# A change to a kernel

A Trainium2 kernel in Tile. Each change is traced through the code before it is run; then its result is given, and at the end why.

## The inputs

From the reference program:

~~~python
D_MODEL = 1024
BATCH = 1
SEQ = 256
DEPTH = 2
GRID_W = 64
CTX_LEN = 256
HEAD_DIM = 64
ATTN_WIDTH = D_MODEL // 2
RET_WIDTH = D_MODEL // 4
POOL_WIDTH = D_MODEL // 4
ATTN_Q_HEADS = ATTN_WIDTH // HEAD_DIM
ATTN_KV_HEADS = 2
ATTN_GROUP = ATTN_Q_HEADS // ATTN_KV_HEADS
KV_WIDTH = ATTN_KV_HEADS * HEAD_DIM
RET_HEADS = RET_WIDTH // HEAD_DIM
POOL_WINDOWS = (2, 4, 8, 16)
POOL_GROUP = POOL_WIDTH // len(POOL_WINDOWS)
MIX_WIDTH = ATTN_WIDTH + RET_WIDTH + POOL_WIDTH
IN_WIDTH = ATTN_WIDTH + 2 * KV_WIDTH + 4 * RET_WIDTH + POOL_WIDTH
Q_BLOCK = 128
RET_CHUNK = 128
ROPE_THETA = 10000.0
D_FF = ((8 * D_MODEL // 3 + 127) // 128) * 128
N_EXPERTS = 8
TOP_K = 2
N_DENSE = (DEPTH + 1) // 2
N_MOE = DEPTH // 2
NORM_EPS = 1e-6
kernel_name = 'hybrid_attn_retention_pool_moe_dit'
_drawn_inputs = setup_inputs
def setup_inputs(seed: int = 0) -> dict:
    key = jax.random.key(seed)
    ks = jax.random.split(key, 26)
    nrm = lambda k, shape, s: jax.random.normal(k, shape, jnp.float32) * s
    base_gamma = 1.0 - 2.0 ** (-5.0 - jnp.arange(RET_HEADS, dtype=jnp.float32))
    base_logit = jnp.log(base_gamma) - jnp.log1p(-base_gamma)
    return {
        'x': nrm(ks[0], (BATCH, SEQ, D_MODEL), 1.0),
        'c': nrm(ks[1], (BATCH, D_MODEL), 1.0),
        'ctx': nrm(ks[2], (BATCH, CTX_LEN, D_MODEL), 1.0),
        'c_ctx': nrm(ks[3], (D_MODEL,), 1.0),
        'w_mod': nrm(ks[4], (DEPTH, D_MODEL, 6 * D_MODEL), 0.5 * D_MODEL ** -0.5),
        'b_mod': nrm(ks[5], (DEPTH, 6 * D_MODEL), 0.02),
        'norm_pre_mix': 1.0 + nrm(ks[6], (DEPTH, D_MODEL), 0.05),
        'norm_post_mix': 1.0 + nrm(ks[7], (DEPTH, D_MODEL), 0.05),
        'norm_pre_ffn': 1.0 + nrm(ks[8], (DEPTH, D_MODEL), 0.05),
        'norm_post_ffn': 1.0 + nrm(ks[9], (DEPTH, D_MODEL), 0.05),
        'w_in': nrm(ks[10], (DEPTH, D_MODEL, IN_WIDTH), D_MODEL ** -0.5),
        'w_out': nrm(ks[11], (DEPTH, MIX_WIDTH, D_MODEL), MIX_WIDTH ** -0.5),
        'q_norm': 1.0 + nrm(ks[12], (DEPTH, HEAD_DIM), 0.05),
        'k_norm': 1.0 + nrm(ks[13], (DEPTH, HEAD_DIM), 0.05),
        'ret_decay_logit': jnp.broadcast_to(base_logit, (DEPTH, 2, RET_HEADS)) + nrm(ks[14], (DEPTH, 2, RET_HEADS), 0.1),
        'pool_w': nrm(ks[15], (DEPTH, len(POOL_WINDOWS), POOL_GROUP, POOL_GROUP), POOL_GROUP ** -0.5),
        'pool_scale': 1.0 + nrm(ks[16], (DEPTH, POOL_WIDTH), 0.05),
        'ffn_w1': nrm(ks[17], (N_DENSE, D_MODEL, D_FF), D_MODEL ** -0.5),
        'ffn_w3': nrm(ks[18], (N_DENSE, D_MODEL, D_FF), D_MODEL ** -0.5),
        'ffn_w2': nrm(ks[19], (N_DENSE, D_FF, D_MODEL), D_FF ** -0.5),
        'moe_router': nrm(ks[20], (N_MOE, D_MODEL, N_EXPERTS), D_MODEL ** -0.5),
        'moe_w1': nrm(ks[21], (N_MOE, N_EXPERTS, D_MODEL, D_FF), D_MODEL ** -0.5),
        'moe_w3': nrm(ks[22], (N_MOE, N_EXPERTS, D_MODEL, D_FF), D_MODEL ** -0.5),
        'moe_w2': nrm(ks[23], (N_MOE, N_EXPERTS, D_FF, D_MODEL), D_FF ** -0.5),
    }
def setup_inputs(seed=0):
    import zlib
    import numpy as np
    out = dict(_drawn_inputs(seed))
    spreads = {}
    factors = {'q_norm': 7.82, 'k_norm': 8.0}
    for name, (base, spread) in spreads.items():
        noise = np.random.default_rng([zlib.crc32(name.encode()), seed]).standard_normal(out[name].shape)
        drawn = base * np.exp(spread * noise) if base else spread * noise
        out[name] = __import__('jax').numpy.asarray(drawn.astype(out[name].dtype))
    for name, factor in factors.items():
        out[name] = (out[name] * factor).astype(out[name].dtype)
    return out
~~~

## The kernel

This version passes the check below. Parts that the changes do not touch are left out, as marked.

~~~python
import math
from contextlib import ExitStack
from itertools import chain
import numpy as np
import concourse.bass as bass
import concourse.tile as tile
from concourse import mybir
F32 = mybir.dt.float32
F32R = mybir.dt.float32r
I32 = mybir.dt.int32
AF = mybir.ActivationFunctionType
OP = mybir.AluOpType
DVE, ACT, PE = mybir.EngineType.DVE, mybir.EngineType.Activation, mybir.EngineType.PE
AX = mybir.AxisListType
PSUM = bass.MemoryType.PSUM
DRAM = bass.MemoryType.DRAM
D = 1024
KB = 8
SEQ = 256
FF = 2816
FB = 22
NE = 8
EPS = 1e-6
WINDOWS = (2, 4, 8, 16)
SLOTS = (128, 160, 128, 128, 128, 64, 64, 64)
RUNS = ((0,), (2,), (3,), (4,), (7,), (1, 6), (5,))
SCRATCH = 4096
RING2, RING3 = 3, 6
MA = 3
NFILL, SPL, FILLS = 2, 4, (1, 1)
SPIN0, SPIN1, SPIN2 = 15, 5, 2
LENT = {11: "few64"}
C_ID, C_TRI, C_IOTA, C_I8, C_CAP, C_COS, C_SIN, C_END = np.cumsum([0, 128, 128, 256, 8, 8, 128, 128]).tolist()
def shape_constants():
    c = np.zeros((128, C_END), np.float32)
    c[:, C_ID:C_ID + 128] = np.eye(128)
    c[:, C_TRI:C_TRI + 128] = np.triu(np.ones((128, 128)), 1)
    c[:, C_IOTA:C_IOTA + 256] = np.arange(256)
    c[:, C_I8:C_I8 + 8] = np.arange(8)
    c[:, C_CAP:C_CAP + 8] = SLOTS
    n = 16
    inv = (np.float32(10000.0) ** (-np.arange(n, dtype=np.float32) / n)).astype(np.float32)
    t = np.arange(SEQ)
    pos = np.stack([t // 64, t % 64], 1).astype(np.float32)
    ang = (pos[:, :, None] * inv).astype(np.float32).astype(np.float64)
    cos = np.stack([np.cos(ang), np.cos(ang)], 2).reshape(2, 128, 64)
    sin = np.stack([-np.sin(ang), np.sin(ang)], 2).reshape(2, 128, 64)
    for i in range(2):
        c[:, C_COS + 64 * i:C_COS + 64 * i + 64] = cos[i]
        c[:, C_SIN + 64 * i:C_SIN + 64 * i + 64] = sin[i]
    dist = (np.arange(384)[None, :] - 128 - np.arange(128)[:, None]).astype(np.float32)
    pool = np.zeros((4, SEQ, SEQ))
    for g, w in enumerate(WINDOWS):
        lo = np.clip(t - w // 2, 0, SEQ)
        hi = np.clip(t + w // 2, 0, SEQ)
        m = t[:, None]
        pool[g] = ((m >= lo) & (m < hi)) / (hi - lo) - (m == t)
    pool = pool.reshape(4, 2, 128, SEQ).transpose(2, 1, 0, 3).reshape(128, 2 * 4 * SEQ)
    return c, dist, np.ascontiguousarray(pool.astype(np.float32))
def finish(steps):
    for _ in steps:
        pass
def weave(main, side, ratio):
    due = 0.0
    for _ in main:
        due += ratio
        while due >= 1:
            due -= 1
            next(side, None)
class Net:
    def __init__(self, tc, I, out, dbg=None):
        self.tc, self.nc, self.I, self.out, self.dbg = tc, tc.nc, I, out, dbg or {}
    def dump(self, name, ap):
        if name in self.dbg:
            self.nc.gpsimd.dma_start(self.dbg[name], ap)
    def latest(self, *engines):
        done = self.nc.cur_bb.bb.instructions
        return [next(i for i in reversed(done) if i.engine == e) for e in engines]
    def behind(self, instructions):
        es = ExitStack()
        for i in instructions:
            es.enter_context(self.tc.issue_after(i))
        return es
    def mm(self):
        return self.ps.tile([128, 512], F32, name="mm", tag="mm", bufs=4)
    def at(self):
        return self.ps.tile([128, 512], F32, name="at", tag="at", bufs=self.nat)
    def md(self):
        return self.ps.tile([128, 512], F32, name="md", tag="md", bufs=1)
    def four(self):
        return [self.at(), self.at(), self.at(), self.md()]
    def s4(self, shape, name, dt=F32):
        return self.tmp.tile(shape, dt, name=name, tag="s4", bufs=5)
    def s2(self, shape, name, dt=F32):
        return self.tmp.tile(shape, dt, name=name, tag="s2", bufs=5)
    def junk(self):
        return self.tmp.tile([128, D], F32, name="junk", tag="junk", bufs=1)
    def features(self):
        return [self.tmp.tile([128, KB, 512], F32R, name=i, tag=i, bufs=1) for i in ("hh", "hl")]
    def rsqrt(self, y, x, pool, scale=1.0):
        v = self.nc.vector
        w = x.shape[-1]
        t = pool.tile([128, w], F32, name="rsq_t", tag="rsq_t", bufs=4)
        q = pool.tile([128, w], F32, name="rsq_q", tag="rsq_q", bufs=4)
        v.tensor_scalar(y.bitcast(I32), x.bitcast(I32), -0.5, float(0x5F3759DF), op0=OP.mult, op1=OP.add)
        v.tensor_mul(t, y, y)
        v.scalar_tensor_tensor(t, t, -3 / 16 * scale, x, op0=OP.mult, op1=OP.mult)
        v.scalar_tensor_tensor(y, t, 9 / 16 * scale, y, op0=OP.add, op1=OP.mult)
        v.tensor_mul(t, y, y)
        v.scalar_tensor_tensor(t, t, 64 / 9 / scale ** 2, x, op0=OP.mult, op1=OP.mult)
        v.scalar_tensor_tensor(q, t, -10 / 3, t, op0=OP.add, op1=OP.mult)
        v.scalar_tensor_tensor(y, q, 5.0, y, op0=OP.add, op1=OP.mult)
    def split(self, hi, lo, x):
        self.nc.scalar.activation(hi, x, AF.Copy)
        self.nc.vector.tensor_sub(lo, x, hi.bitcast(F32))
    def wload(self, src, a, n):
        tag = self.lent.pop(0) if self.lent else None
        if tag:
            t = self.work.tile([128, 2048], F32, name="w", tag=tag, bufs=MA if tag == "acts" else 1)
        else:
            r = self.rings[self.turn % len(self.rings)]
            self.turn += 1
            t = r.tile([128, 2048], F32, name="w", tag="w")
        self.nc.sync.dma_start(t, src)
        return t.rearrange("p (a n) -> p a n", a=a)
    def wsplit(self, x, place=None):
        a, n = x.shape[1], x.shape[2]
        if place is None:
            self.hturn += 1
            p = self.hls[self.hturn % len(self.hls)]
            place = [p.tile([128, 1024], F32R, name=i, tag=i) for i in ("wh", "wl")]
        h, l = place
        hv = h.rearrange("p (a n) -> p a n", a=a)
        lv = l.rearrange("p (a n) -> p a n", a=a)
        self.split(hv, lv, x)
        return hv, lv
    def block(self, src, n, k):
        return self.wload(src[k * n // 2048], 2048 // n, n)
    def units(self, src, n, back=False, pace=0, ahead=None, place=lambda k: None, order=None):
        a = 2048 // n
        for k in order or range(0, KB, a):
            w = ahead or self.block(src, n, k)
            ahead = None
            js = list(range(0, a, a // 2))
            if back and k + a == KB:
                js.reverse()
            for j in js:
                yield k + j, a // 2, self.wsplit(w[:, j:j + a // 2], place(k + j))
            self.fill(pace)
    def product(self, units, outs, op, tail):
        units = iter(units)
        total = KB
        done, held = 0, []
        first = True
        for k0, nk, w in units:
            if len(held) == 0 and total - done > tail * nk:
                for k in range(nk):
                    for t in outs:
                        op(outs[t], t, k0 + k, w[0][:, k], w[1][:, k], first, False)
                    first = False
                yield
# ... lines 162 to 164 left out
        n = sum(h[1] for h in held)
        for t in outs:
            i = 0
            for k0, nk, w in held:
                for k in range(nk):
                    i += 1
                    op(outs[t], t, k0 + k, w[0][:, k], w[1][:, k], first and i == 1, i == n)
            yield
    def mm3(self, out, a, b, start, stop):
        mm = self.nc.tensor.matmul
        mm(out, lhsT=a[0], rhs=b[0], start=start, stop=False)
        mm(out, lhsT=a[0], rhs=b[1], start=False, stop=False)
        mm(out, lhsT=a[1], rhs=b[0], start=False, stop=stop)
    def spin(self, p, n, w):
        for _ in range(n):
            self.nc.tensor.matmul(p[:, :w], lhsT=self.ident, rhs=self.cst[:, :w], start=True, stop=True)
    def setup(self):
        nc, tc, I = self.nc, self.tc, self.I
        k = self.const
        def con(shape, name, dt=F32):
            return k.tile(shape, dt, name=name)
        tmp_ = tc.tile_pool(name="tmp", bufs=1, reuse_waits="tile")
        tmp = tmp_.__enter__()
        cvec = tmp.tile([16, 128], F32, name="cvec")
# ... lines 189 to 195 left out
        rows = tmp.tile([52, 128], F32, name="rows")
# ... lines 197 to 207 left out
        cs = tmp.tile([16, 128], F32, name="cs")
# ... lines 209 to 231 left out
        self.gscr = self.scr.tile([2, 2, 2, D], F32, name="gscr")
    def decays(self):
        nc, I = self.nc, self.I
        con = lambda shape, name: self.const.tile(shape, F32, name=name)
# ... lines 236 to 238 left out
        na, u, s, s2, r_ = (tmp.tile([128, 16], F32, name=f"dec{i}", bufs=1) for i in range(5))
# ... lines 240 to 257 left out
    def source(self, i):
        src = self.I["x"] if i < 2 else self.I["ctx"]
        return src[(i % 2) * 128:(i % 2) * 128 + 128]
    def mod_group(self, l, g, ms=(), split=0):
        nc, I = self.nc, self.I
        tile_ = lambda name: self.tmp.tile([128, 512], F32, name=name, tag="mod", bufs=2)
# ... lines 264 to 307 left out
        def col(i, j0):
            dst = self.modc[l][i]
            nc.vector.tensor_copy(dst.rearrange("p m (j f) -> p f j m", j=2), tv[:, :, j0:j0 + 2, 0:2])
        def scale(i, gain):
            s = self.modc[l][i]
            f = self.fcol[:, gain:gain + 8]
            for m in range(2):
                nc.vector.scalar_tensor_tensor(s[:, m], s[:, m], 1.0, f, op0=OP.add, op1=OP.mult)
# ... lines 316 to 330 left out
    def fill(self, n=1):
        for _ in range(n):
            next(self.filler, None)
    def gate_tile(self, l, g, m):
        t = self.s4([128, D], "gate")
        s = self.gscr[l, g, m]
        self.nc.gpsimd.dma_start(t, bass.AP(tensor=s.tensor, offset=s.offset, ap=[[0, 128], [1, D]]))
        return t
    def rstd(self, src, junk, n=D):
        nc = self.nc
        w = len(src)
        ss = self.small.tile([128, w, 2], F32, name="ss", tag="ss", bufs=6)
        for i, pieces in enumerate(src):
            for j, x in enumerate(pieces):
                nc.scalar.activation(junk[i][:, :x.shape[-1]], x, AF.Square, accum_out=ss[:, i, j:j + 1])
        return self.scale(ss if len(src[0]) == 2 else ss[:, :, 0:1], n)
    def scale(self, ss, n, r=None):
        nc = self.nc
        w = ss.shape[1]
        ms = self.small.tile([128, w], F32, name="ms", tag="ms", bufs=6)
        if ss.shape[2] == 2:
            nc.vector.scalar_tensor_tensor(ms, ss[:, :, 0], n * EPS, ss[:, :, 1], op0=OP.add, op1=OP.add)
        else:
            nc.vector.tensor_scalar(ms, ss[:, :, 0], n * EPS, None, op0=OP.add)
        if r is None:
            r = self.small.tile([128, w], F32, name="rstd", tag="rstd", bufs=6)
        self.rsqrt(r, ms, self.small, n ** 0.5)
        return r
    def begin(self, xin, hh, hl, wq):
        nc, v = self.nc, self.nc.vector
        A, B = self.modc[0][:2]
# ... lines 362 to 367 left out
        for q in range(4):
# ... lines 369 to 390 left out
            for b, t in enumerate(tr):
# ... lines 392 to 396 left out
                for m in range(2):
# ... lines 398 to 400 left out
                    else:
                        v.tensor_scalar(h[:, c], t[:, c], A[:, m, k:k + 1], B[:, m, k:k + 1], op0=OP.mult, op1=OP.add)
                self.split(hh[:, k], hl[:, k], h)
            yield
    def table_tiles(self):
        T = lambda name, *shape: self.tmp.tile([128, *shape], F32, name=name)
        return ([T(f"gain{l}", 2, 64) for l in range(2)],
                [T(f"rope{l}", 2, 2, 2, 64) for l in range(2)],
                [T(name, 384) for name in ("dist", "rf", "rb")])
    def tables(self):
        nc, v, I = self.nc, self.nc.vector, self.I
# ... lines 412 to 423 left out
        for gain, rope in zip(self.gain, self.rope):
            v.tensor_scalar(gain[:, 0], gain[:, 0], 0.125, None, op0=OP.mult)
            for i in range(2):
                for t in range(2):
# ... lines 428 to 430 left out
                    for h in range(2):
                        v.tensor_mul(r5[:, :, h], sinv[:, t, :, h], g5[:, :, 1 - h])
        v.tensor_scalar(rf, dist, 0.0, None, op0=OP.max)
        v.tensor_scalar(rb, dist, -1.0, 0.0, op0=OP.mult, op1=OP.max)
    def prenorm(self, l, which, m, hh, hl):
        nc = self.nc
        A, B = self.modc[l][which], self.modc[l][which + 1]
# ... lines 438 to 443 left out
        for k0 in range(0, KB, 2):
# ... lines 445 to 451 left out
            for k in range(2):
# ... lines 453 to 455 left out
                else:
                    nc.vector.tensor_scalar(h[:, k], p[:, 256 * k:256 * k + 256], a, b, op0=OP.mult, op1=OP.add)
            self.split(hh[:, k0:k0 + 2, c], hl[:, k0:k0 + 2, c], h)
    def postnorm(self, l, which, tiles, src, g):
        nc = self.nc
# ... lines 461 to 472 left out
    def mixer(self, l, pool, xin=None):
        nc, I = self.nc, self.I
        v = nc.vector
        need = l == 0
        QT = (0, 1, 2, 3) if need else (0, 1)
        QN = 128 * len(QT)
        rate = 2 if need else 1
        hh, hl = self.features() if need else self.fh
        s4, s2 = self.s4, self.s2
        sl = lambda shape, name, dt=F32: pool.tile(shape, dt, name=name, tag="sl", bufs=4)
# ... lines 483 to 486 left out
        ahead = self.tc.tile_pool(name=f"early{l}", bufs=1, side="right", reuse_waits="tile")
        early = ahead.__enter__()
        def tok(cols, n, tiles, evac, ahead=None, tail=1):
            out = {t: self.mm() for t in tiles}
            def op(o, t, k, wh, wl, start, stop):
                s = slice(t * 128, t * 128 + 128)
                self.mm3(o[:, :n], (hh[:, k, s], hl[:, k, s]), (wh, wl), start, stop)
            yield from self.product(self.units(I["w_in"][l, cols // 256:(cols + n) // 256], n, pace=rate * 512 // n, ahead=ahead), out, op, tail)
            for t in tiles:
                evac(t, out[t])
        qk = {}
        def ev_q(t, p):
            if t not in qk:
                qk[t] = sl([128, 10, 64], "qk")
            nc.scalar.activation(qk[t][:, 0:8].rearrange("p h d -> p (h d)"), p, AF.Copy)
        vt = pool.tile([128, 4, 128], F32, name="vt")
        def ev_kv(t, p):
            if t not in qk:
                qk[t] = sl([128, 10, 64], "qk")
            nc.scalar.activation(qk[t][:, 8:10].rearrange("p h d -> p (h d)"), p[:, 0:128], AF.Copy)
            nc.scalar.activation(vt[:, t], p[:, 128:256], AF.Copy)
        qT = early.tile([128, 8, QN], F32R, name="qT")
        kT = early.tile([128, 2, 2, 512], F32R, name="kT")
        def prep(t):
# ... lines 511 to 515 left out
            ss = self.small.tile([128, 10], F32, name="qss", tag="qss")
            v.tensor_reduce(ss[:, :nh], sq[:, :nh], axis=AX.X, op=OP.add)
            v.tensor_scalar(ss[:, :nh], ss[:, :nh], 1.0 / 64, EPS, op0=OP.mult, op1=OP.add)
            r = self.small.tile([128, 10], F32, name="qr", tag="qr")
# ... lines 520 to 560 left out
        if xin is not None:
            more, self.filler = self.filler, iter(())
            ready = self.begin(xin, hh, hl, I["w_in"][l, 0:2])
            next(ready)
            load_tables = self.tables()
# ... lines 566 to 576 left out
        else:
            proj = tok(512, 256, (2, 3, 0, 1), ev_kv, self.ahead, KB)
            next(proj)
            next(proj)
            self.prenorm(l, 0, 0, hh, hl)
            finish(chain(proj, tok(0, 512, QT, ev_q)))
        self.dump(f"qT{l}", qT.bitcast(F32))
        self.dump(f"kT{l}", kT.bitcast(F32))
        mha, mla = (pool.tile([128, 4, QN], F32R, name=f"mixa{i}") for i in range(2))
        def attend():
# ... lines 587 to 589 left out
            for pr in range(4):
                kv = pr // 2
                pT = {}
                for h in (2 * pr, 2 * pr + 1):
# ... lines 594 to 596 left out
                    for t in QT:
# ... lines 598 to 603 left out
                        mx = self.small.tile([128, 1], F32, name="mx", tag="mx", bufs=4)
                        v.tensor_reduce(mx, sp[:, :n], axis=AX.X, op=OP.max, negate=True)
                        sm = self.small.tile([128, 1], F32, name="sm", tag="sm", bufs=4)
                        pe = s2([128, 512], "pe")
# ... lines 608 to 629 left out
        def project_qk():
            out = {b: self.mm() for b in range(4)}
            def op_qk(o, b, k, wh, wl, start, stop):
                n = QN if b < 2 else 512
                s = slice(b * 128, b * 128 + 128)
                self.mm3(o[:, :n], (wh[:, s], wl[:, s]), (hh[:, k, :n], hl[:, k, :n]), start, stop)
            yield from self.product(self.units(I["w_in"][l, 3:5], 512, pace=rate), out, op_qk, 1)
            qq, kk = self.features()
# ... lines 638 to 653 left out
        rv = sl([128, 4, 256], "rv")
        sg = sl([128, len(QT), 256], "sg")
        pp = sl([128, len(QT), 256], "pp")
        def ev_gp(t, p):
            nc.scalar.activation(sg[:, t], p[:, 0:256], AF.Copy)
            v.tensor_copy(pp[:, t], p[:, 256:512])
        def values():
            yield from tok(1280, 256, (0, 1, 2, 3), lambda t, p: nc.scalar.activation(rv[:, t], p[:, :256], AF.Copy))
            r3 = rv.rearrange("p t (h d) -> p (t h) d", d=64)
            mu = self.small.tile([128, 16], F32, name="mu", tag="mu", bufs=1)
            v.tensor_reduce(mu, r3, axis=AX.X, op=OP.add)
            v.tensor_scalar(mu, mu, 1.0 / 64, None, op0=OP.mult)
            v.tensor_tensor(r3, r3, mu[:, :, None].to_broadcast([128, 16, 64]), op=OP.subtract)
        def pool_tokens():
            band, ys = [], []
            for m in range(2):
                t = pool.tile([128, 4, 256], F32, name="band", tag="band", bufs=2)
                nc.sync.dma_start(t, I["band"][:, m * 1024:(m + 1) * 1024].rearrange("p (g t) -> p g t", g=4))
                band.append(t)
            wp = pool.tile([128, 2, 128], F32, name="wp")
# ... lines 674 to 695 left out
            mp.extend(pool.tile([128, 2, QN], F32R, name="mp", tag="band", bufs=2) for _ in range(2))
# ... lines 697 to 705 left out
        if need:
            res = self.es.enter_context(self.tc.tile_pool(name="res", bufs=1, side="right", reuse_waits="tile"))
            self.res_t = [res.tile([128, D], F32, name=f"res{i}") for i in range(2)]
            self.ctx_pool = self.tc.tile_pool(name="resc", bufs=1, side="right", reuse_waits="tile")
            res = self.ctx_pool.__enter__()
            self.res_t += [res.tile([128, D], F32, name=f"res{i}") for i in (2, 3)]
            for i in range(4):
                nc.gpsimd.dma_start(self.res_t[i], self.source(i))
        else:
            self.ctx_pool.__exit__(None, None, None)
            more = self.es.enter_context(self.tc.tile_pool(name="ring2", bufs=RING2, side="right", reuse_waits="tile"))
            self.rings = [self.ring] * 4 + [more] * RING2
            self.route = self.es.enter_context(self.tc.tile_pool(name="route", bufs=1, side="right", reuse_waits="tile"))
            self.router()
        def mixed(k, s):
            return (mha[:, k, s], mla[:, k, s]) if k < 4 else [t[:, k % 2, s] for t in (mr if k < 6 else mp)]
# ... lines 722 to 736 left out
        def retain():
            ro = sl([128, len(QT), 4, 64], "ro")
            pair = []
            for hd in range(4):
                dd = decay.pop(0)
                dx, dc = dd[:, 0], dd[:, 1]
                if hd < 3:
                    decay.append(decay_table(hd + 1))
                def win(d):
                    return bass.AP(tensor=d.tensor, offset=d.offset, ap=[list(d.ap[0]), [128, 2], [1, 256]])
                def scores(r, kt, q0, d):
                    sp = self.at()
                    for i, t in enumerate((kt + 1, kt)):
                        s = slice(t * 128, t * 128 + 128)
                        for j, q in enumerate((ret["qd"], ret["qz"])):
                            nc.tensor.matmul(sp[:, i * 256:i * 256 + 256], lhsT=ret["kp"][:, hd, s], rhs=q[:, hd, q0:q0 + 256],
                                             start=j == 0, stop=j == 1)
                    v.tensor_tensor(r, sp.rearrange("p (a q) -> p a q", a=2), win(d), op=OP.mult)
# ... lines 755 to 764 left out
                if hd % 2:
                    op = self.at()
                    for side in range(len(sides)):
                        n = len(sides[side])
                        for b in range(n):
                            for i, (h, x) in enumerate(pair):
# ... lines 771 to 782 left out
        def normed(p, ro, b):
            nq = len(QT)
            nt = nq * 2
            x = p[:, :QN].rearrange("p (t h d) -> p t h d", h=2, d=64)
# ... lines 787 to 789 left out
            var = self.small.tile([128, 8], F32, name="var", tag="var")
            v.tensor_reduce(var[:, :nt].rearrange("p (t h) -> p t h", h=2), sq[:, :nq], axis=AX.X, op=OP.add)
            v.tensor_scalar(var[:, :nt], var[:, :nt], 1.0 / 64, EPS, op0=OP.mult, op1=OP.add)
            rr = self.small.tile([128, 8], F32, name="rr", tag="rr")
# ... lines 794 to 805 left out
        order = (2, 3, 0, 1) if need else QT
        outs = {(t, i): self.mm() for t in order for i in range(1 if need else 2)}
        def op_out(o, to, k, wh, wl, start, stop):
            t, i = to
            s = slice(t * 128, t * 128 + 128)
            c = slice(0, 512) if need else slice(i * 512, i * 512 + 512)
            self.mm3(o, mixed(k, s), (wh[:, c], wl[:, c]), start, stop)
        w = I["w_out"][l]
        if need:
            side = self.product(self.units(w[0:2], 512, back=True, pace=1), outs, op_out, 1)
        else:
            side = self.product(self.units(w, 1024, pace=1, order=(0, 2, 6, 4)), outs, op_out, 2)
        weave(retain(), side, 0.75 if need else 1.5)
        finish(side)
        if need:
            more = {(t, 1): o for t, o in zip(order, self.four())}
            outs.update(more)
            u = self.units(w[2:4], 512, pace=1,
                           place=lambda k: [sl([128, 1024], "wx", F32R) for _ in range(2)] if k >= 4 else None)
            finish(self.product(u, more, op_out, 4))
        g = {}
        if need:
            post = lambda t: self.postnorm(l, 0, (t,), [[outs[t, 0], outs[t, 1]]], g)
            for t in order[:2]:
                post(t)
            self.rest = lambda: [post(t) for t in order[2:]]
        else:
            self.logits([[outs[t, 0], outs[t, 1]] for t in order])
    def router(self):
        nc, v = self.nc, self.nc.vector
        A, B = self.modc[1][2], self.modc[1][3]
        early = lambda shape, name: self.route.tile(shape, F32, name=name)
# ... lines 838 to 853 left out
    def product_router(self, src):
        nc = self.nc
        xT = self.tmp.tile([128, KB, 256], F32, name="xT", tag="hh", bufs=1)
# ... lines 857 to 875 left out
    def logits0(self):
        self.l0 = self.small.tile([128, 2, NE], F32, name="l0", bufs=1)
        self.nc.vector.tensor_copy(self.l0, self.product_router(self.res_t))
    def logits(self, outs):
        nc, v = self.nc, self.nc.vector
        res, l0 = self.res_t[:2], self.l0
        gate = self.gate_tile(1, 0, 0)
        pn = [self.s4([128, D], "pn") for _ in outs]
        halves = [(t, half, slice(half * 512, half * 512 + 512)) for t in range(2) for half in range(2)]
        ss = self.small.tile([128, 2, 2], F32, name="ss", tag="ss", bufs=6)
        for t, half, c in halves:
            nc.scalar.activation(self.junk()[:, :512], outs[t][half], AF.Square, accum_out=ss[:, t, half:half + 1])
            v.tensor_mul(pn[t][:, c], outs[t][half], gate[:, c])
        r = self.scale(ss, D)
        f = self.product_router(pn)
        ss = self.small.tile([128, 2, 2], F32, name="ss", tag="ss", bufs=6)
# ... lines 892 to 897 left out
        for t in range(2):
            v.scalar_tensor_tensor(self.lgt[:, t], l0[:, t], self.rs[:, t:t + 1], self.bias, op0=OP.mult, op1=OP.add)
    def up(self, h, hh, hl, c):
        o, (wh, wl) = h
        for k in range(KB):
            self.mm3(o[:, c], (wh[:, k], wl[:, k]), (hh[:, k, c], hl[:, k, c]), k == 0, k == KB - 1)
    def dense(self, pool):
        nc, I = self.nc, self.I
        v = nc.vector
        hh, hl = self.features()
        acc = [pool.tile([128, D], F32, name=f"acc{t}") for t in range(4)]
        fb = 0
        for part, nb in enumerate((6, 6, 6, 4)):
            ah = pool.tile([128, 6, 512], F32R, name="ah", tag="ah", bufs=1)
            al = pool.tile([128, 6, 512], F32R, name="al", tag="al", bufs=1)
            for b0 in range(0, nb, 2):
# ... lines 914 to 916 left out
                if fb + b0 == 0:
                    self.prenorm(0, 2, 1, hh, hl)
                    parts.append(split(1))
                    with self.behind(self.latest(DVE, ACT)):
# ... lines 921 to 926 left out
                else:
                    steps = None
                    for m in (1, 0):
                        if m == 0:
                            self.prenorm(0, 2, m, hh, hl)
                        for b in blocks:
                            for h in b:
                                self.up(h, hh, hl, slice(256 * m, 256 * m + 256))
                for b in range(2):
                    if steps:
                        for h, c in steps[2 * b:2 * b + 2]:
                            self.up(h, hh, hl, c)
                    (h1, _), (h3, _) = blocks[b]
                    g = self.s2([128, 512], "g")
# ... lines 941 to 972 left out
        g = {m: self.gate_tile(0, 1, m) for m in (1, 0)}
        self.fh = hh, hl = self.features()
        self.ahead = self.block(I["w_in"][1, 2:3], 256, 0)
        for m in (1, 0):
            for t in (2 * m, 2 * m + 1):
                self.postnorm(0, 1, (t,), [[acc[t][:, 0:512], acc[t][:, 512:]]], g)
            if m:
                self.prenorm(1, 0, m, hh, hl)
                self.fill(NFILL)
    def experts(self, pool):
        nc, I = self.nc, self.I
        v = nc.vector
        sm = lambda shape, name, dt=F32: pool.tile(shape, dt, name=name)
        cst = self.cst
        i8 = cst[:, C_I8:C_I8 + 8]
        onesr = pool.tile([128, 128], F32R, name="onesr", tag="G", bufs=1)
        tri = pool.tile([128, 128], F32R, name="tri", tag="GT", bufs=1)
        v.tensor_copy(onesr, self.ones)
        v.tensor_copy(tri, cst[:, C_TRI:C_TRI + 128])
        A, B = self.modc[1][2], self.modc[1][3]
# ... lines 993 to 996 left out
        many = [128, 2, NE, NE]
        beat = sm([128, 2, NE, 2 * NE], "beat")
        this, other = lg[:, :, :, None].to_broadcast(many), lg[:, :, None].to_broadcast(many)
# ... lines 1000 to 1007 left out
        idle = self.at()
        self.spin(idle, SPIN1, 512)
        p = self.at()
        for t in range(2):
            for s in range(t + 1):
                nc.tensor.matmul(p[:, t * 8:t * 8 + 8], lhsT=tri if s == t else onesr, rhs=sel[:, s],
                                 start=s == 0, stop=s == t)
        for s in range(2):
            nc.tensor.matmul(p[:, 16:24], lhsT=onesr, rhs=sel[:, s], start=s == 0, stop=s == 1)
        self.spin(idle, SPIN2, 512)
        w0 = sm([128, 2], "w0")
        v.tensor_mul(w0, rs, sel[:, :, 0].bitcast(F32))
        before = sm([128, 3, NE], "before")
        v.tensor_copy(before, p[:, :24].rearrange("p (t e) -> p t e", t=3))
        cnt = before[:, 2]
        accs = pool.tile([128, 2, D], F32, name="macc", tag="hT", bufs=1)
        pieces = [accs[:, t, c:c + 512] for t in range(2) for c in (0, 512)]
        iota = cst[:, C_IOTA:C_IOTA + 256]
        def places(name, base, n, rk, w, bufs):
            P = pool.tile([128, 2, 128], F32, name=name, tag=name, bufs=bufs)
            for t in range(2):
                v.tensor_scalar(P[:, t].rearrange("p (a s) -> p a s", s=n),
                                iota[:, None, base:base + n].to_broadcast([128, 128 // n, n]), rk(t), w(t) if w else None,
                                op0=OP.is_equal, **(dict(op1=OP.mult) if w else {}))
            return P
        def gather(base, n, rk, w):
            P = places("P", base, n, rk, w, 1)
            if n < 128:
                few = pool.tile([128, 4, 8 * n], F32, name="few", tag=f"few{n}", bufs=1)
                xs = few[:, 0].rearrange("p (k s) -> p k s", s=n)
            else:
                xh = pool.tile([128, KB, 128], F32R, name="xh", tag="xh", bufs=1)
                xl = pool.tile([128, KB, 128], F32R, name="xl", tag="xl", bufs=1)
            for q in range(2):
                p = self.at()
                for k in range(4):
                    d = (4 * q + k) * 128
                    for t in range(2):
                        nc.tensor.matmul(p[:, k * 128:k * 128 + n], lhsT=res[t][:, d:d + 128], rhs=P[:, t, :n],
                                         start=t == 0, stop=t == 1)
                xg = xs[:, 4 * q:4 * q + 4] if n < 128 else pool.tile([128, 4, 128], F32, name="xg", tag="xg", bufs=1)
                for k in range(4):
                    kk = 4 * q + k
                    a, b = A[:, 0, kk:kk + 1], B[:, 0, kk:kk + 1]
                    if q:
                        nc.scalar.activation(xg[:, k, :n], p[:, k * 128:k * 128 + n], AF.Identity, scale=a, bias=b)
                    else:
                        v.tensor_scalar(xg[:, k, :n], p[:, k * 128:k * 128 + n], a, b, op0=OP.mult, op1=OP.add)
                s = slice(4 * q, 4 * q + 4)
                if n == 128:
                    self.split(xh[:, s], xl[:, s], xg)
            return (xh, xl) if n == 128 else (xs, few)
        def act(n, h1, h3, w, before, few):
            nb = w // 128
            c = w if n == 128 else max(128, w * n // 128)
            r = w * n // c
            s1 = pool.tile([128, 512], F32, name="mg", tag="mg", bufs=2)
# ... lines 1065 to 1069 left out
            if n == 128:
                a = before[-1][2] if len(before) % 2 else pool.tile([128, 4, 512], F32R, name="ma2", tag="acts", bufs=MA)
                o = a[:, 2 * (len(before) % 2):][:, :2]
                self.split(o[:, 0, :w], o[:, 1, :w], p[:, :w])
                o = o.rearrange("p i (b s) -> p i b s", s=128)
                return o[:, 0], o[:, 1], a
            g = few[:, 1 + len(before) // 2, 4 * n * (len(before) % 2):][:, :4 * n]
            nc.scalar.activation(g[:, :nb * n].rearrange("p (j i s) -> p i j s", i=c // 128, s=n),
                                 p[:, :nb * n].rearrange("p (i j s) -> p i j s", i=c // 128, s=n), AF.Copy)
            return (g.rearrange("p (b s) -> p b s", s=n),)
        def up(w1, w3, xs, ns):
            aT = [[] for _ in xs]
            late = []
            for c0 in range(0, FF, 512):
# ... lines 1084 to 1091 left out
                for i, w in enumerate((w1, w3)):
                    for k0, nk, t, us in self.units2(w, c0, n, 128 in ns):
                        for x, h, m in zip(xs, hs, ns):
                            if m < 128:
                                c = max(128, n * m // 128)
                                for k in range(k0, k0 + nk):
                                    for j in range(n // c):
# ... lines 1099 to 1109 left out
                        late = ()
                late = (dst.append(act(m, h1, h3, n, dst, x[1])) for m, x, (h1, h3), dst, n in zip(ns, xs, hs, aT, [n] * len(ns)))
                if c0 + n == FF:
                    finish(late)
# ... lines 1114 to 1134 left out
        def combine(base, n, rk, gt_, y, first, last=False):
            sums = []
            p = self.at()
            G = places("G", base, n, rk, None, 1)
# ... lines 1139 to 1142 left out
            GT = pool.tile([128, 256], F32R, name="GT", tag="GT", bufs=1)
            nc.scalar.activation(GT, p[:, :256], AF.Copy)
            gcol = pool.tile([128, 1], F32, name="gcol", tag="gcol", bufs=2)
# ... lines 1146 to 1151 left out
            ys = pool.tile([128, 4, 512], F32R, name="ys", tag="acts", bufs=MA)
# ... lines 1153 to 1157 left out
            for t in range(2):
                for half in range(2):
                    o = sums[2 * t + half] if last else self.at()
                    r = slice(0, 128) if n == 128 else slice(64 * half, 64 * half + 64)
                    for i, x in enumerate(parts[half % len(parts)]):
                        nc.tensor.matmul(o, lhsT=GT[r, t * 128:(t + 1) * 128], rhs=x[r], start=i == 0 and not last, stop=i == 1)
                    a = pieces[2 * t + half]
# ... lines 1165 to 1169 left out
        def weights(e, static):
            def at_(name):
                a = I[name]
                return a[e] if static else a[bass.ds(e, 1)].rearrange("o b p n -> (o b) p n")
            w1, w3, w2 = at_("moe_w1"), at_("moe_w3"), at_("moe_w2")
            return w1, w3, lambda f: w2[f // 2]
        def ready(pos, t):
            ns = [min(128, SLOTS[pos] - b) for b in range(0, SLOTS[pos], 128)]
            t[pos] = ns, []
            for i, n in enumerate(ns):
                if pos:
                    t[pos][1].append(gather(128 * i, n, lambda t: rankp[:, t, pos:pos + 1], lambda t: rs[:, t:t + 1]))
                else:
                    t[pos][1].append(gather(0, n, lambda t: before[:, t, 0:1], first_w))
                yield
        def last_gate():
            g = pool.tile([128, D], F32, name="fgate", tag="xh", bufs=1)
            s = self.gscr[1, 1, 0]
            nc.gpsimd.dma_start(g, bass.AP(tensor=s.tensor, offset=s.offset, ap=[[0, 128], [1, D]]))
            return g
        def output(outs, src, g):
            for t in range(2):
                ss = self.small.tile([128, 1, 2], F32, name="ss", tag="ss", bufs=6)
                for half in range(2):
                    c = slice(half * 512, half * 512 + 512)
                    junk = pool.tile([128, 512], F32, name="junk", tag="mg", bufs=2)
                    nc.scalar.activation(junk, src[2 * t + half], AF.Square, accum_out=ss[:, 0, half:half + 1])
                    v.tensor_mul(outs[2 * t + half], src[2 * t + half], g[:, c])
                r = self.scale(ss, D)
                for half in range(2):
                    c = slice(half * 512, half * 512 + 512)
                    v.scalar_tensor_tensor(outs[2 * t + half], outs[2 * t + half], r, res[t][:, c], op0=OP.mult, op1=OP.add)
                    nc.sync.dma_start(self.out[t * 128:(t + 1) * 128, c], outs[2 * t + half])
        first = True
        cur = {}
        first_w = lambda t: w0[:, t:t + 1]
        finish(ready(0, cur))
        with self.behind(self.latest(DVE, ACT)):
# ... lines 1208 to 1254 left out
            v.tensor_sub(over[:, :NE], cnt, capE)
            v.tensor_scalar(over[:, :NE], over[:, :NE], 0.0, None, op0=OP.max)
            v.tensor_reduce(over[:, NE:NE + 1], over[:, :NE], axis=AX.X, op=OP.max)
            overi = sm([128, NE + 1], "overi", I32)
            v.tensor_copy(overi, over)
            rest = sm([128, 2, NE], "rest")
            v.tensor_tensor(rest, rank, capE[:, None].to_broadcast([128, 2, NE]), op=OP.subtract)
        for i, run in enumerate(RUNS):
            if i == 1:
                n_over = nc.values_load(overi[0:1, NE:NE + 1], min_val=0, max_val=SEQ)
            if i == len(RUNS) - 1:
                fgate = last_gate()
            ups, w2s = [], []
            for pos in run:
                ns, xs = cur[pos]
                if pos == 0:
                    w1, w3, w2 = weights(0, True)
                else:
                    e = nc.values_load(orderi[0:1, pos:pos + 1], engines=[mybir.EngineType.SP], min_val=0, max_val=NE - 1)
                    w1, w3, w2 = weights(e, False)
                ups.append(up(w1, w3, xs, ns))
                w2s.append(w2)
            nxt = {}
            side = chain(*(ready(pos, nxt) for pos in (RUNS[i + 1] if i + 1 < len(RUNS) else ())))
            hold = self.behind([] if i else routed)
            for c, aTs in enumerate(zip(*ups)):
                if c > 0:
                    next(side, None)
                else:
                    hold.close()
            finish(side)
            *_, yss = zip(*(down(w2, aT, cur[pos][0]) for pos, aT, w2 in zip(run, aTs, w2s)))
            for pos, ys in zip(run, yss):
                for b, (n, y) in enumerate(zip(cur[pos][0], ys)):
                    sums = combine(128 * b, n, lambda t: rankp[:, t, pos:pos + 1], lambda t: gatep[:, t, pos:pos + 1], y, first,
                                   i == len(RUNS) - 1)
                    first = False
            cur = nxt
        outs = pool.tile([128, 4, 512], F32, name="outs", tag="few64", bufs=1)
        outs = [outs[:, i] for i in range(4)]
        output(outs, sums, fgate)
        for a, o in zip(pieces, sums):
            nc.scalar.activation(a, o, AF.Copy)
        with self.tc.If(n_over > 0):
            with self.tc.For_i(0, NE, 1) as e:
                n_e = nc.values_load(overi[0:1, bass.ds(e, 1)], min_val=0, max_val=SEQ)
                for base in (0, 128):
                    with self.tc.If(n_e > base):
                        col = pool.tile([128, 2, 2, 1], F32, name="col", tag="col", bufs=1)
                        nc.sync.dma_start(col[:, 0], rest[:, :, bass.ds(e, 1)])
                        nc.sync.dma_start(col[:, 1], gate[:, :, bass.ds(e, 1)])
                        w1, w3, w2 = weights(e, False)
                        rk = lambda t: col[:, 0, t]
                        for aT in up(w1, w3, [gather(base, 128, rk, lambda t: rs[:, t:t + 1])], [128]):
                            pass
                        for y, in down(w2, aT, [128]):
                            pass
                        combine(base, 128, rk, lambda t: col[:, 1, t], y, False)
            output(outs, pieces, last_gate())
    def units2(self, w, c0, n, split):
        a = 2048 // n
        for k in range(0, KB, a):
            t = self.wload(w[c0 // 256 + k // a], a, n)
            yield k, a, t, [self.wsplit(t[:, j:j + a // 2]) for j in range(0, a, a // 2)] if split else None
    def run(self, upto=9):
        tc, nc = self.tc, self.nc
        with ExitStack() as es:
            self.es = es
            def pools(es, **bufs):
                p = lambda n, **a: es.enter_context(tc.tile_pool(name=f"{n}_{part}", reuse_waits="tile", **a))
                for n, b in bufs.items():
                    setattr(self, n, p(n, bufs=b, space=PSUM) if n == "ps" else p(n, bufs=b))
            self.const = es.enter_context(tc.tile_pool(name="const", bufs=1))
            self.small = es.enter_context(tc.tile_pool(name="small", bufs=2))
            self.ring = es.enter_context(tc.tile_pool(name="ring", bufs=4))
            self.rings, self.turn, self.lent = [self.ring], 0, []
            self.scr = es.enter_context(tc.tile_pool(name="scr", bufs=1, space=DRAM))
            self.nat, part = 3, "setup"
            with ExitStack() as trunk:
                pools(trunk, ps=1, hl=3, tmp=1)
                self.hls, self.hturn = [self.hl], 0
                self.setup()
                part = "mix0"
                with ExitStack() as ph:
                    pools(ph, work=1)
                    xin = []
                    for i in range(4):
                        t = self.s4([128, D], "xin")
                        nc.sync.dma_start(t, self.source(i))
                        xin.append(t)
                    self.filler = chain(*(self.mod_group(l, g) for l, g in ((0, 1), (0, 2))))
                    self.mixer(0, self.work, xin)
                    self.fill(99)
                for i in range(4):
                    self.dump(f"x0_{i}", self.res_t[i])
                if upto < 1:
                    return
                part = "dense"
                with ExitStack() as ph:
                    pools(ph, hx=1, work=1)
                    self.hls = [self.hl] * 3 + [self.hx]
                    self.filler = chain(self.mod_group(1, 0, (0, 1), KB), self.mod_group(1, 1, (0,), KB), self.mod_group(1, 2, (0,), SPL))
                    self.dense(self.work)
                for i in range(4):
                    self.dump(f"y0_{i}", self.res_t[i])
                if upto < 2:
                    return
                part = "mix1"
                with ExitStack() as ph:
                    pools(ph, work=1)
                    self.hls = [self.hl]
                    self.mixer(1, self.work)
                    self.fill(99)
                for i in range(2):
                    self.dump(f"x1_{i}", self.res_t[i])
                if upto < 3:
                    return
            self.nat, part = 4, "moe"
            pools(es, ps=1, hl=4, work=1)
            self.hls = [self.hl]
            more = es.enter_context(tc.tile_pool(name="ring3", bufs=RING3, side="right", reuse_waits="tile"))
            n = self.turn % len(self.rings)
            self.rings, self.turn = self.rings[n:] + self.rings[:n] + [more] * RING3, 0
            self.lent = [LENT.get(i) for i in range(max(LENT) + 1)]
            self.experts(self.work)
_ONE = ("ffn_w1", "ffn_w3", "ffn_w2", "moe_router", "moe_w1", "moe_w3", "moe_w2", "x", "c", "ctx")
_INS = ("x", "c", "ctx", "c_ctx", "w_mod", "b_mod", "norm_pre_mix", "norm_post_mix", "norm_pre_ffn", "norm_post_ffn",
        "w_in", "w_out", "q_norm", "k_norm", "ret_decay_logit", "pool_w", "pool_scale", "ffn_w1", "ffn_w3", "ffn_w2",
        "moe_router", "moe_w1", "moe_w3", "moe_w2")
def blocks(w, *widths):
    out, c = [], 0
    for n in widths:
        a = 2048 // n
        x = w[..., c:c + n].reshape(*w.shape[:-2], -1, a, 128, n)
        out.append(np.moveaxis(x, -3, -2).reshape(*w.shape[:-2], -1, 128, 2048))
        c += n
    return np.concatenate(out, -3)
def packed(name, a):
    if name == "w_in":
        return blocks(a, 512, 256, 512, 256, 512)
    if name == "w_out":
        return np.stack([blocks(a[0], 512, 512), blocks(a[1], 1024)])
    if name == "w_mod":
        first = blocks(a[0, :, :2 * D], *[256] * 8).reshape(2, 4, 128, 2048)[::-1].swapaxes(0, 1).reshape(8, 128, 2048)
        rest = blocks(a, 2048, 2048, 2048).reshape(2, 3, 8, 128, 2048)
        return np.stack([np.stack([first, *rest[0, 1:]]), rest[1]])
    if name in ("moe_w1", "moe_w3"):
        return blocks(a, *[512] * 5, 256)
    if name in ("ffn_w1", "ffn_w3"):
        return blocks(a, *[256] * 11)
    if name in ("moe_w2", "ffn_w2"):
        return blocks(a, 1024)
    return a
def host_arrays(inputs):
    arrays = {}
    for name in _INS:
        a = np.asarray(inputs[name])
        if name in _ONE:
            a = a.reshape(a.shape[1:])
        arrays[name] = np.ascontiguousarray(packed(name, a))
    arrays["cst"], arrays["dist"], arrays["band"] = shape_constants()
    return arrays
def kernel(**inputs):
# ... lines 1418 to 1420 left out
    arrays, I = {}, {}
    for name, a in host_arrays(inputs).items():
        arrays[f"in_{name}_dram"] = a
        I[name] = nc.dram_tensor(f"in_{name}_dram", a.shape, mybir.dt.from_np(a.dtype), kind="ExternalInput").ap()
    out = nc.dram_tensor("out_0_dram", (SEQ, D), F32, kind="ExternalOutput").ap()
# ... lines 1426 to 1430 left out
~~~

## The check

Each version is built for the chip and then run in the instruction-level simulator with its race detector on. The run must end, and the outputs must be finite and agree with the reference within bounds. A version can fail by a data race, a semaphore race, a deadlock, NaN or inf, wrong values, a read of memory that it has not written, or a refusal by the build. The simulator fills memory that was never written with NaN and refuses most reads of bytes that still belong to an earlier tile. Tile gives a tile its slot at its first write; tiles of one tag take their slots in the order in which the code first writes them, while other ready work may be reordered; a deadlock over slots is found when the kernel is built.

## Change 1, to the kernel above

~~~diff
--- before.py
+++ after.py
@@ -22,14 +22,13 @@
 NE = 8
 EPS = 1e-6
 WINDOWS = (2, 4, 8, 16)
-SLOTS = (128, 160, 128, 128, 128, 64, 64, 64)
-RUNS = ((0,), (2,), (3,), (4,), (7,), (1, 6), (5,))
+SLOTS = (64, 160, 128, 128, 64, 64, 64, 64)
+RUNS = ((0,), (2,), (4,), (3,), (5,), (1, 6), (7,))
 SCRATCH = 4096
 RING2, RING3 = 3, 6
-MA = 3
+MA = 4
 NFILL, SPL, FILLS = 2, 4, (1, 1)
 SPIN0, SPIN1, SPIN2 = 15, 5, 2
-LENT = {11: "few64"}
 C_ID, C_TRI, C_IOTA, C_I8, C_CAP, C_COS, C_SIN, C_END = np.cumsum([0, 128, 128, 256, 8, 8, 128, 128]).tolist()
 def shape_constants():
     c = np.zeros((128, C_END), np.float32)
@@ -114,13 +113,9 @@
         self.nc.scalar.activation(hi, x, AF.Copy)
         self.nc.vector.tensor_sub(lo, x, hi.bitcast(F32))
     def wload(self, src, a, n):
-        tag = self.lent.pop(0) if self.lent else None
-        if tag:
-            t = self.work.tile([128, 2048], F32, name="w", tag=tag, bufs=MA if tag == "acts" else 1)
-        else:
-            r = self.rings[self.turn % len(self.rings)]
-            self.turn += 1
-            t = r.tile([128, 2048], F32, name="w", tag="w")
+        r = self.rings[self.turn % len(self.rings)]
+        self.turn += 1
+        t = r.tile([128, 2048], F32, name="w", tag="w")
         self.nc.sync.dma_start(t, src)
         return t.rearrange("p (a n) -> p a n", a=a)
     def wsplit(self, x, place=None):
@@ -1033,7 +1028,7 @@
         def gather(base, n, rk, w):
             P = places("P", base, n, rk, w, 1)
             if n < 128:
-                few = pool.tile([128, 4, 8 * n], F32, name="few", tag=f"few{n}", bufs=1)
+                few = pool.tile([128, 4, 8 * n], F32, name="few", **(dict(tag="acts", bufs=MA) if n == 64 else dict(tag="few32", bufs=1)))
                 xs = few[:, 0].rearrange("p (k s) -> p k s", s=n)
             else:
                 xh = pool.tile([128, KB, 128], F32R, name="xh", tag="xh", bufs=1)
@@ -1290,7 +1285,7 @@
                                    i == len(RUNS) - 1)
                     first = False
             cur = nxt
-        outs = pool.tile([128, 4, 512], F32, name="outs", tag="few64", bufs=1)
+        outs = pool.tile([128, 4, 512], F32, name="outs", tag="acts", bufs=MA)
         outs = [outs[:, i] for i in range(4)]
         output(outs, sums, fgate)
         for a, o in zip(pieces, sums):
@@ -1327,7 +1322,7 @@
             self.const = es.enter_context(tc.tile_pool(name="const", bufs=1))
             self.small = es.enter_context(tc.tile_pool(name="small", bufs=2))
             self.ring = es.enter_context(tc.tile_pool(name="ring", bufs=4))
-            self.rings, self.turn, self.lent = [self.ring], 0, []
+            self.rings, self.turn = [self.ring], 0
             self.scr = es.enter_context(tc.tile_pool(name="scr", bufs=1, space=DRAM))
             self.nat, part = 3, "setup"
             with ExitStack() as trunk:
@@ -1375,7 +1370,6 @@
             more = es.enter_context(tc.tile_pool(name="ring3", bufs=RING3, side="right", reuse_waits="tile"))
             n = self.turn % len(self.rings)
             self.rings, self.turn = self.rings[n:] + self.rings[:n] + [more] * RING3, 0
-            self.lent = [LENT.get(i) for i in range(max(LENT) + 1)]
             self.experts(self.work)
 _ONE = ("ffn_w1", "ffn_w3", "ffn_w2", "moe_router", "moe_w1", "moe_w3", "moe_w2", "x", "c", "ctx")
 _INS = ("x", "c", "ctx", "c_ctx", "w_mod", "b_mod", "norm_pre_mix", "norm_post_mix", "norm_pre_ffn", "norm_post_ffn",
~~~

### Trace

1. The hunks in the diff's order.
   - Constants: `SLOTS[0]` goes 128→64 and `SLOTS[4]` 128→64. `RUNS` becomes 0 | 2 | 4 | 3 | 5 | 1,6 | 7. `MA` goes 3→4 and `LENT` is removed. These touch `C_CAP`, `capE`, the `ns` lists and the bufs of tag "acts".
   - `wload`: the lent branch is removed, so every load takes a ring slot.
   - `gather`: `few` with n=64 moves to tag "acts" with bufs `MA`. With n=32 it stays in "few32".
   - `outs`: moves from "few64" to "acts".
   - `run`: both assignments of `self.lent` are removed.

2. Names. Are there leftover readers of `self.lent` or `LENT`? The printed uses were in `wload` and the two lines in `run`, and all are gone. `few64` had three printed users: `gather`, `outs` and `LENT`. None is left. The names close.

3. Space. "acts" goes from 3 to 4 slots. `few` is [128,4,512] F32, which is 8192 bytes per partition, as are `ma2`, `ys` and `outs`. The one slot of "few64" (8192 bytes) disappears. The growth is 0, and "few32" stays at 4096 bytes.

4. Capacities. Does position 0 at 64 lose tokens? `c[:, C_CAP:C_CAP + 8] = SLOTS` follows the constant. `v.tensor_sub(over[:, :NE], cnt, capE)` sends any excess to the `For_i` path, with `rest = rank - capE`. How `capE` is mapped to experts is in lines left out, but it reads the same constant. `gather(0, 64, before[:, t, 0:1], first_w)` with `places` makes [128, 2, 128] by repeating 64 columns, and only `P[:, t, :n]` is read. The values close.

5. The first run with n=64. `ns=[64]`, so `128 in ns` is False, `units2` yields no split, and matmuls use `t` directly, as for other 64 positions. `act` writes `few[:, 1 + len(before) // 2, ...]`: six chunks give len 0..5, hence rows 1,1,2,2,3,3 of 4. `self.latest(DVE, ACT)` after the gather finds both engines, since q=1 uses `nc.scalar.activation`. This holds.

6. `outs` and the overflow path. `outs` is written by `output` and written again by `output(outs, pieces, last_gate())` inside the `If`, so its slot stays taken through the `For_i`. There, `up` at n=128 needs three `ma2` tiles and `combine` then one `ys`. Three slots remain of four, exactly the three that "acts" had before. No new shortage arises in the loop.

7. Slots of "acts" in the main runs. A 128-wide position takes `ma2` at `len(before)` 0, 2 and 4, so three tiles, each read by `down`. `next(side, None)` runs at c=1, so the next run's gather comes after chunk 0's `ma2` and before the second and third.
   - Run (0): `few0`, then `ys`. Run (2) follows with `xh`.
   - Run (2): `ma2`a, `few4`, `ma2`b, `ma2`c make 4 of 4; `ys` takes one freed after `down`. It fits.
   - Run (4): `few4` and `ys`.
   - Run (3): `ma2`a, `few5`, `ma2`b, `ma2`c make 4. It fits.
   - Run (5): `few5`; the side gathers position 1 (`xh`, "few32") and position 6 (`few6`), then comes `ys`.
   - Run (1,6): `few6` is live on entry. Position 1 has ns [128, 32]. The order of first writes is `ma2`a, `few7`, `ma2`b, `ma2`c. With `few6` that is five tiles for four slots.

8. Can one of the four holders be released before `ma2`c is written?
   - `few7` is read by run (7), whose work comes later; it stays.
   - `few6` holds the gathered input and the activations of position 6, and its last reader is position 6's `down`.
   - `ma2`a and `ma2`b are read by position 1's `down`.
   
   In the code all of `up` precedes `down`. Only pulling `down`'s early blocks ahead of the blocked `self.split(o[:, 0, :w], ...)` would free a slot. By data alone, blocks f=0..7 read only `ma2`a, so that is conceivable.

9. What does the blocked split hold meanwhile? `s1` is tag "mg" with bufs=2. The order of `act` calls near the end is position 1 chunk 4 (128), chunk 4 (32), chunk 5 (128), chunk 5 (32), then position 6 chunks 4 and 5. The chunk 5 split of the 128 part writes into the same `ma2`c (len 5, `before[-1][2]`), so it is blocked too. If `p` in that split depends on `s1`, as the shape suggests, and has no bank to be formed in, both "mg" slots are held by the two blocked acts. Then chunk 5 (32) and position 6's chunks 4 and 5 cannot be evacuated. Their `h1`/`h3` stay in PSUM, and `few6` cannot be completed or released.

10. PSUM for an early `down`. The moe part has four "mm" and four "at" banks, 8 in all; the Trainium skill's PSUM page gives 8 banks per partition, so there is no further bank. Un-evacuated `h` tiles come earlier in code order than `down`'s accumulators. Where they share a tag and leave it no free slot, the accumulators cannot be allocated before the blocked acts move. Then `ma2`a is never read by `down`, and the circle is closed: `ma2`c waits for `ma2`a, `ma2`a for `down`, `down` for banks, and the banks for acts behind `ma2`c. The lines of `down`, and the tags of `hs` and its accumulators, are left out, so this last link is not proved.

11. Comparison with the former layout, for the same place. There, run (1,6) had three "acts" slots for exactly three `ma2` tiles, and the next `few` waited on "few64" until position 6's `down` was over. Nothing of run (1,6) depended on that waiting tile. Merging the tags lets the next run's `few7` take a slot that the current run needs for itself. That is a change of dependency, not just of place.

12. Removed loan. Load index 11 now takes a ring slot. The rings rotate over four plus `RING2` and `RING3` slots, and each load waits for its slot's readers. It costs time at most.

13. Weighing. No race, bad operand or stale read turned up: releases are tracked per tile, and `outs` is written before it is read. The one fault is the demand for five "acts" tiles in run (1,6) against four slots, with one of them kept for run (7). It escapes only if `down` can run its first blocks before `up`'s last acts. The forecast is a slot deadlock found at the build, with real doubt because `down` is not printed.

Verdict before the run: it deadlocks (chance of passing: 39 in 100).

### Result

The version deadlocked.

~~~text
DeadlockException: Deadlock detected!
Tile ma2_12650 (needed by I-12461, BassTileLoopBlock from kernel.py::1294) is waiting for a slot of tag 'acts' of pool 'work_moe' (bufs=4); only 1 of that tag's slots is held (by outs_12407), but this control-flow block can't start until as many are free as its body uses.
If the tiles on a line above must be live at the same time, raise bufs= for their tag or give some of them another tag.
  line 1420, in kernel: with tile.TileContext(nc) as tc:
~~~

## Trying a fix

Line 1294 is `with self.tc.For_i(0, NE, 1) as e:`. The message says that `outs` holds one of the four "acts" slots while the loop block waits for as many as its body uses. Under each `base` the body asks for three `ma2` tiles and one `ys`, four in all, so likely all four slots; three are free. `outs` cannot be released first, because `output(outs, pieces, last_gate())` writes it again after the loop. Moving `outs` from "few64" to "acts" set this off, and step 6 wrongly counted three free slots as enough. One repair is to end the life of `outs` before the `If`. Writing the second output in place over `pieces` does so; a tag of its own would cost 8192 bytes per partition again.

~~~diff
--- before.py
+++ after.py
@@ -1306,5 +1306,5 @@
                             pass
                         combine(base, 128, rk, lambda t: col[:, 1, t], y, False)
-            output(outs, pieces, last_gate())
+            output(pieces, pieces, last_gate())
     def units2(self, w, c0, n, split):
         a = 2048 // n
~~~

With its last readers the DMAs of the first `output`, `outs` can be released before the control-flow block, which then finds four free slots. No tile or byte is added. In place, each half of `pieces` is squared before `tensor_mul` overwrites it, and `res` is added afterwards with equal operand shapes, so the values stay. The main runs were scheduled as far as `outs`, so the shortage of run (1,6) did not stop them. Unprinted block accounting and checks never reached remain the risk. Chance of passing: 85 in 100.

The patched version passed the check.

The pass confirms that `outs`, held across the loop, was what refused the block. The tries' "likely all four slots" remains a reading of the message, and the patched version was not run on a chip. The patch cures the fault and keeps the merged tag. It gives up an overlap: on the overflow path, `tensor_mul` must now wait for the Square of the same half. A fresh "acts" tile made after the loop, inside the `If`, would also end the life of `outs` before the block, but that version was not run.

## Why change 1 failed

The deciding rule, as the message puts it for this loop: the control-flow block cannot start until as many slots of the tag are free as its body uses, and a tile written before the block and again after it keeps its slot throughout. Before the change `outs` lay in "few64". The loop gathers only at n = 128 and never uses that tag, so nothing outside the loop kept one of the slots it needed.

On a chip. The build stops while the instructions are being ordered, so no program exists and nothing reaches a chip.

The trace in hindsight. The forecast was right, but by a wrong cause. Step 6 stood at the faulty place and closed it: "No new shortage arises in the loop." Its count, "exactly the three that "acts" had before", is right but does not carry that conclusion, because the body is held to what it uses under four bufs; under three bufs, as in the kernel before the change, which passes, the same tiles share three slots.

Step 13's "one fault", run (1,6) with five tiles, did not stop the build: `outs` was already placed and nothing else held "acts", so those runs had been ordered. The patched version leaves `few` in "acts" with four slots and passes, so that demand was met. Steps 8 to 10, and the circle called "closed" in step 10, rested on the unprinted `down`, on a guess in step 9 that `p` depends on `s1`, whose lines are left out, and on guesses about banks. How the five tiles were served stays unknown.

To carry over. When a tile has a tag that a loop or `If` body also uses for other tiles, and it is written before the block, left alone in it and used after it, count the slots of that tag that the body's new tiles use, read here as those tiles up to `bufs`, against the slots left free at entry, because the builder reported here that the block cannot start until that many are free.
